# A change to a kernel

A Trainium2 kernel in raw Bass for eight cores. Each change is traced through the code before it is run; then its result is given, and at the end why.

## The inputs

From the reference program:

~~~python
D_MODEL = 1024
BATCH = 8
SEQ = 2048
DEPTH = 4
GRID_W = 64
CTX_LEN = 256
N_MIXERS = 3
Q_BLOCK = 128
ROPE_THETA = 10000.0
LN_EPS = 1e-5
RMS_EPS = 1e-6
NEG_INF = -1e30
A_HEADS = 8
A_KV_HEADS = 2
A_HEAD_DIM = 128
B_HEADS = 16
B_KV_HEADS = 4
B_HEAD_DIM = 64
WINDOW = 128
C_HEADS = 8
C_HEAD_DIM = 64
N_GROUPS = 4
EXPERTS_PER_GROUP = 8
EXPERT_FF = 512
TOP_K = 2
N_A = (DEPTH + 2) // 3
N_B = (DEPTH + 1) // 3
N_C = DEPTH // 3
DEEPNORM_ALPHA = (2.0 * DEPTH) ** 0.25
DEEPNORM_BETA = (8.0 * DEPTH) ** -0.25
kernel_name = 'hybrid_diffusion_backbone'
def setup_inputs(seed: int = 0) -> dict:
    key = jax.random.key(seed)
    ks = iter(jax.random.split(key, 32))
    D = D_MODEL
    def nrm(shape, scale):
        return jax.random.normal(next(ks), shape, jnp.float32) * scale
    a_qkv = (A_HEADS + 2 * A_KV_HEADS) * A_HEAD_DIM
    b_qkv = (B_HEADS + 2 * B_KV_HEADS) * B_HEAD_DIM
    c_qkv = 3 * 2 * C_HEADS * C_HEAD_DIM
    n_exp = N_GROUPS * EXPERTS_PER_GROUP
    return {
        'x': nrm((BATCH, SEQ, D), 1.0),
        'c': nrm((BATCH, D), 1.0),
        'ctx': nrm((BATCH, CTX_LEN, D), 1.0),
        'c_ctx': nrm((D,), 1.0),
        'w_mod': nrm((DEPTH, D, 6 * D), 0.5 * D ** -0.5),
        'b_mod': nrm((DEPTH, 6 * D), 0.02),
        'ln_gain': 1.0 + nrm((DEPTH, 2, D), 0.02),
        'ln_bias': nrm((DEPTH, 2, D), 0.02),
        'a_w_qkv': nrm((N_A, D, a_qkv), D ** -0.5),
        'a_q_gain': 1.0 + nrm((N_A, A_HEAD_DIM), 0.02),
        'a_k_gain': 1.0 + nrm((N_A, A_HEAD_DIM), 0.02),
        'a_w_o': nrm((N_A, A_HEADS * A_HEAD_DIM, D), DEEPNORM_BETA * (A_HEADS * A_HEAD_DIM) ** -0.5),
        'b_w_qkv': nrm((N_B, D, b_qkv), D ** -0.5),
        'b_sink': nrm((N_B, B_HEADS), 0.5),
        'b_w_o': nrm((N_B, B_HEADS * B_HEAD_DIM, D), DEEPNORM_BETA * (B_HEADS * B_HEAD_DIM) ** -0.5),
        'c_w_qkv': nrm((N_C, D, c_qkv), D ** -0.5),
        'c_lam_q1': nrm((N_C, C_HEAD_DIM), 0.1),
        'c_lam_k1': nrm((N_C, C_HEAD_DIM), 0.1),
        'c_lam_q2': nrm((N_C, C_HEAD_DIM), 0.1),
        'c_lam_k2': nrm((N_C, C_HEAD_DIM), 0.1),
        'c_subln_gain': 1.0 + nrm((N_C, 2 * C_HEAD_DIM), 0.02),
        'c_w_o': nrm((N_C, 2 * C_HEADS * C_HEAD_DIM, D), DEEPNORM_BETA * (2 * C_HEADS * C_HEAD_DIM) ** -0.5),
        'moe_w_group': nrm((DEPTH, D, N_GROUPS), D ** -0.5),
        'moe_b_group': nrm((DEPTH, N_GROUPS), 0.01),
        'moe_w_expert': nrm((DEPTH, D, n_exp), D ** -0.5),
        'moe_b_expert': nrm((DEPTH, n_exp), 0.01),
        'moe_w_gate': nrm((DEPTH, N_GROUPS, EXPERTS_PER_GROUP, D, EXPERT_FF), D ** -0.5),
        'moe_w_up': nrm((DEPTH, N_GROUPS, EXPERTS_PER_GROUP, D, EXPERT_FF), D ** -0.5),
        'moe_w_down': nrm((DEPTH, N_GROUPS, EXPERTS_PER_GROUP, EXPERT_FF, D), DEEPNORM_BETA * EXPERT_FF ** -0.5),
    }
~~~

## The kernel

This version passes the check below. Parts that the changes do not touch are left out, as marked.

~~~python
# ... lines 1 to 4 stand in the diff
import concourse.mybir as mybir
from concourse.bass_utils import run_bass_kernel_spmd
F32 = mybir.dt.float32
BF16 = mybir.dt.bfloat16
I32 = mybir.dt.int32
AF = mybir.ActivationFunctionType
ALU = mybir.AluOpType
AX = mybir.AxisListType
D = 1024
SEQ = 2048
NCTX = 256
NT = SEQ + NCTX
NTILE = NT // 128
DEPTH = 4
ALPHA = (2.0 * DEPTH) ** 0.25
# ... lines 20 to 23 left out
DMA_RING = 8
RING_OF = {"conv": 3}
def ring_len(name):
# ... lines 27 to 37 stand in the diff
        self.dma = dma
        self.sig = 0
        self.dsem = None
        self.dval = 0
        self.idx = idx
        self.bg = False
class Prog:
    ENGS = ("pe", "act", "dve", "pool", "sp")
    def __init__(self, nc):
        self.nc = nc
        self.ops = []
        self.last_w = {}
        self.readers = {}
# ... lines 51 to 56 stand in the diff
            lw = self.last_w.get(b)
            if lw is not None:
                deps.add(lw)
        for b in w:
            lw = self.last_w.get(b)
            if lw is not None:
                deps.add(lw)
            for x in self.readers.get(b, ()):
                deps.add(x)
        if eng in self.bar:
            deps |= self.bar.pop(eng)
        idx = len(self.ops)
# ... lines 69 to 74 stand in the diff
            if len(h) >= rl:
                deps.add(h[-rl])
            h.append(idx)
        else:
            self.last_on[eng] = idx
        for b in r:
            self.readers.setdefault(b, []).append(idx)
        for b in w:
            self.last_w[b] = idx
            self.readers[b] = []
        self.ops.append(op)
        return idx
    def barrier(self):
        s = set(self.last_on.values())
        for h in self.dma_hist.values():
            s |= {d for d in h[-DMA_RING:] if not self.ops[d].bg}
        for e in self.ENGS:
            self.bar[e] = set(s) | self.bar.get(e, set())
    def pe(self, fn, r=(), w=()):
        return self.add("pe", fn, r, w)
    def act(self, fn, r=(), w=()):
        return self.add("act", fn, r, w)
    def dve(self, fn, r=(), w=()):
        return self.add("dve", fn, r, w)
    def pool(self, fn, r=(), w=()):
        return self.add("pool", fn, r, w)
    def dma(self, eng, fn, r=(), w=(), bg=False, ring=None):
        return self.add(eng, fn, r, w, dma=True, bg=bg, ring=ring)
    def emit(self):
        nc = self.nc
# ... lines 105 to 110 stand in the diff
                    continue
                if dop.eng == "pe" and op.eng == "pe" and not op.dma:
                    continue
                needed.add(d)
# ... lines 115 to 117 left out
        for op in ops:
            if op.dma:
                n = dcount[op.ring]
                dcount[op.ring] += 1
                rl = ring_len(op.ring)
                op.dsem = (op.ring, n % rl)
                op.dval = 16 * (n // rl + 1)
            else:
                last_compute[op.eng] = op.idx
        for e, i in last_compute.items():
            needed.add(i)
        for op in ops:
            if not op.dma and op.idx in needed:
                cnt[op.eng] += 1
                op.sig = cnt[op.eng]
        with contextlib.ExitStack() as es:
            csem = {e: es.enter_context(nc.semaphore("s_" + e)) for e in self.ENGS}
            dsem = {}
            for e in dcount:
                for k in range(min(ring_len(e), dcount[e])):
                    dsem[(e, k)] = es.enter_context(nc.semaphore("d_%s_%d" % (e, k)))
            block = es.enter_context(nc.Block())
# ... lines 140 to 168 stand in the diff
                            last = ((n - 1 - k) // rl) * rl + k
                            eng.wait_ge(dsem[(e, k)], 16 * (last // rl + 1))
            @block.tensor
            def _(eng):
                run("pe", eng)
            @block.scalar
            def _(eng):
                run("act", eng)
            @block.vector
            def _(eng):
                run("dve", eng)
            @block.gpsimd
            def _(eng):
                run("pool", eng)
            @block.sync
            def _(eng):
                run("sp", eng)
def _consts():
    ident = np.eye(128, dtype=np.float32)
# ... lines 188 to 197 left out
    def tab(hd):
# ... lines 199 to 204 left out
        for p in range(128):
# ... lines 206 to 209 left out
            ang = (pos * inv[f]).astype(np.float32)
            out[0, p] = np.cos(ang)
            out[1, p] = np.sin(ang)
        return out
    mask = np.zeros((128, 6, 512), np.float32)
    k = np.arange(128)[:, None]
    q = np.arange(512)[None, :]
    for ri in range(6):
        rel = ri - 1
        mask[:, ri, :] = (np.abs(q - rel * 128 - k) <= 128).astype(np.float32)
    aux = np.zeros((128, 384), np.float32)
    aux[:, 0:128] = np.arange(128)[None, :]
    aux[:, 128:256] = (np.arange(128)[:, None] < np.arange(128)[None, :])
    aux[:, 256] = np.arange(128)
    aux[:, 257] = np.arange(128) - 1
    aux[:, 264:296] = 32 - np.arange(32)[None, :]
# ... lines 226 to 232 stand in the diff
    "x": [SEQ, D], "c": [D], "ctx": [NCTX, D], "c_ctx": [D],
    "w_mod": [4, D, 6 * D], "b_mod": [4, 6 * D], "ln_gain": [4, 2, D], "ln_bias": [4, 2, D],
    "a_w_qkv": [2, D, 1536], "a_q_gain": [2, 128], "a_k_gain": [2, 128], "a_w_o": [2, D, D],
    "b_w_qkv": [1, D, 1536], "b_sink": [1, 16], "b_w_o": [1, D, D],
    "c_w_qkv": [1, D, 3072], "c_lam_q1": [1, 64], "c_lam_k1": [1, 64], "c_lam_q2": [1, 64], "c_lam_k2": [1, 64],
    "c_subln_gain": [1, 128], "c_w_o": [1, D, D],
    "moe_w_group": [4, D, 4], "moe_b_group": [4, 4], "moe_w_expert": [4, D, 32], "moe_b_expert": [4, 32],
    "moe_w_gate": [4, 4, 8, D, 512], "moe_w_up": [4, 4, 8, D, 512], "moe_w_down": [4, 4, 8, 512, D],
# ... lines 241 to 243 left out
def build_nc(n_layers=DEPTH):
    nc = bass.Bass("TRN2", target_bir_lowering=False)
    I = {k: nc.dram_tensor(k, v, F32, kind="ExternalInput").ap() for k, v in INPUT_SHAPES.items()}
    out = nc.dram_tensor("out", [SEQ, D], F32, kind="ExternalOutput").ap()
    xs = nc.dram_tensor("xs_scr", [NT, D], F32, kind="Internal").ap()
    md = nc.dram_tensor("md_scr", [4, 2, 6 * D], F32, kind="Internal").ap()
    hd_ = nc.dram_tensor("h_scr", [NT, D], BF16, kind="Internal").ap()
    ys = nc.dram_tensor("y_scr", [MAXB * 128, D], F32, kind="Internal").ap()
    wc = [nc.dram_tensor("wc_scr%d" % k, [32, 128, WSLOT], BF16, kind="Internal").ap() for k in range(n_layers)]
    base = [16512]
    def alloc(name, shape, dt, off=None):
        nbytes = int(np.prod(shape[1:])) * (2 if dt == BF16 else 4)
        if off is None:
            off = base[0]
            base[0] += (nbytes + 63) // 64 * 64
        return nc.alloc_sbuf_tensor_at(name, shape, dt, offset=off)
    identF = alloc("identF", [128, 128], F32)
    ones_bf = alloc("ones_bf", [128, 128], BF16)
    identB = alloc("identB", [128, 128], BF16)
# ... lines 263 to 269 left out
    lnp = alloc("lnp", [128, 2, D], F32)
    gb = alloc("gb", [128, 2, D], F32)
    wr = alloc("wr", [128, 8, 36], F32)
    brb = alloc("brb", [128, 36], F32)
    aux = alloc("aux", [128, 384], F32)
    ltri = alloc("ltri", [128, 128], BF16)
    dest = alloc("dest", [128, 2, NTILE], I32)
    wts = alloc("wts", [128, 2, NTILE], F32)
    lst = alloc("lst", [128, MAXB], I32)
    btab = alloc("btab", [1, 68, 4], I32)
    rscr = alloc("rscr", [128, 32], F32)
# ... lines 281 to 287 stand in the diff
    cosT = alloc("cosT", [128, SEQ], F32, W0 + 42 * KB)
    sinT = alloc("sinT", [128, SEQ], F32, W0 + 50 * KB)
    lamv = alloc("lamv", [128, 4, 64], F32, W0 + 66 * KB)
# ... lines 291 to 298 stand in the diff
    wring = [alloc("wring%d" % i, [128, 8, 128], BF16, M0 + 2 * KB * i) for i in range(4)]
    w_o = alloc("w_o", [128, 8, D], BF16, M0)
    hF = [alloc("hF%d" % i, [128, D], F32, W0 + 72 * KB + 4 * KB * i) for i in range(2)]
    hB = [alloc("hB%d" % i, [128, 8, 128], BF16, W0 + 80 * KB + 2 * KB * i) for i in range(2)]
    Lall = alloc("Lall", [128, NTILE, 36], F32, M0 + 28 * KB)
    xg = [alloc("xg%d" % i, [128, D], BF16, M0 + 2 * KB * i) for i in range(4)]
# ... lines 305 to 308 left out
    yo = [alloc("yo%d" % i, [128, D], F32, M0 + 20 * KB + 4 * KB * i) for i in range(2)]
    rA = [alloc("rA%d" % i, [128, NTILE, 32], F32, M0 + 2304 * i) for i in range(6)]
    rB = [alloc("rB%d" % i, [128, NTILE], F32, M0 + 6 * 2304 + 128 * i) for i in range(16)]
    rC = [alloc("rC%d" % i, [128, 32, NTILE], F32, M0 + 16 * KB + 2304 * i) for i in range(2)]
    rI = [alloc("rI%d" % i, [128, 2, NTILE], I32, M0 + 21 * KB + 256 * i) for i in range(4)]
# ... lines 314 to 319 stand in the diff
    S = [alloc("S%d" % i, [128, 512], F32, M0 + 18 * KB + 2 * KB * i) for i in range(5)]
    hTf = alloc("hTf", [128, 8, 128], F32, M0 + 18 * KB + 2 * KB * 3)
    qz = alloc("qz", [128, 2, 512], BF16, M0 + 18 * KB + 2 * KB * 4)
    Bs = [alloc("B%d" % i, [128, 512], BF16, M0 + 28 * KB + KB * i) for i in range(4)]
    xt = [alloc("xt%d" % i, [128, D], F32, M0 + 32 * KB + 4 * KB * i) for i in range(2)]
    end = M0 + 40 * KB
    assert end <= 229344, end
    wm = [alloc("wm%d" % i, [128, 8, 512], F32, W0 + 16 * KB * i) for i in range(2)]
    m_sb = alloc("m_sb", [2, 6 * D], F32, W0 + 32 * KB)
    bm = alloc("bm", [2, 6 * D], F32, W0 + 56 * KB)
    ps = [nc.alloc_psum_tensor("ps%d" % i, [128, 512], F32) for i in range(8)]
    PS = ["ps%d" % i for i in range(8)]
    P = Prog(nc)
    P.dma("sp", lambda e: e.dma_start(out=identF[:], in_=I["k_ident"]), w=["identF"])
# ... lines 334 to 337 left out
    P.dma("sp", lambda e: e.dma_start(out=aux[:], in_=I["k_aux"]), w=["aux"])
    P.dma("pool", lambda e: e.dma_start(out=ltri[:], in_=I["k_aux"][:, 128:256]), w=["ltri"])
    P.dma("pool", lambda e: e.dma_start(out=identB[:], in_=I["k_ident"]), w=["identB"])
# ... lines 341 to 384 left out
    def layer_norm_tile(src, dst, nm_src, nm_dst):
        st6 = rscr[:, 0:12].rearrange("p (a b) -> p a b", a=2)
        mv = rscr[:, 12:14]
        for h in range(2):
            P.dve(lambda e, h=h: e.bn_stats(out=st6[:, h, :], in_=src[:, h * 512:(h + 1) * 512]), r=[nm_src], w=["st6"])
        P.dve(lambda e: e.bn_aggr(out=mv, in_=rscr[:, 0:12]), r=["st6"], w=["mv"])
        P.act(lambda e: e.activation(out=rscr[:, 14:15], in_=rscr[:, 13:14], func=AF.Ln, bias=small[:, 0:1], scale=1.0),
              r=["mv", "small"], w=["sd"])
        P.act(lambda e: e.activation(out=rscr[:, 15:16], in_=rscr[:, 14:15], func=AF.Exp, scale=-0.5), r=["sd"], w=["rstd"])
        P.dve(lambda e: e.tensor_scalar(out=rscr[:, 16:17], in0=rscr[:, 12:13], scalar1=rscr[:, 15:16], scalar2=-1.0,
                                        op0=ALU.mult, op1=ALU.mult), r=["mv", "rstd"], w=["nb"])
        P.act(lambda e: e.activation(out=dst, in_=src, func=AF.Identity, scale=rscr[:, 15:16], bias=rscr[:, 16:17]),
              r=[nm_src, "rstd", "nb"], w=[nm_dst])
        P.pool(lambda e: e.tensor_tensor(out=dst, in0=dst, in1=lnp[:, 0, :], op=ALU.mult), r=[nm_dst, "lnp"], w=[nm_dst])
        P.pool(lambda e: e.tensor_tensor(out=dst, in0=dst, in1=lnp[:, 1, :], op=ALU.add), r=[nm_dst, "lnp"], w=[nm_dst])
    def build_hT_tile(src, nm_src, t, sc_slot, sh_slot, pb2):
# ... lines 401 to 405 left out
        for c in range(8):
# ... lines 407 to 409 left out
            if c % 2 == 0:
                P.act(lambda e, pin=pin, dst=dst, c=c: e.activation(out=dst, in_=pin, func=AF.Identity,
                                                                    scale=modT[:, sc_slot, c:c + 1],
# ... lines 413 to 427 left out
    def conv_one():
        i, ex, q = cvq.pop(0)
        src = wsrc_of(i)[q][ex]
        P.dma("pool", lambda e: e.dma_start(out=wc[i][ex][:, q * 4096:(q + 1) * 4096], in_=src), w=["wc_%d_%d" % (i, ex)], bg=True, ring="conv")
# ... lines 432 to 441 left out
    def gather_tile(t):
        k = t % 4
        for q in range(2):
            P.dma("pool", lambda e, q=q: e.indirect_dma_start(
# ... lines 446 to 468 stand in the diff
    def layer(i):
        kind, jj = i % 3, i // 3
        last = (i == DEPTH - 1)
        need_ctx = not last
        n_tok_tiles = NTILE if need_ctx else 16
# ... lines 474 to 476 left out
        scale = hd ** -0.5
# ... lines 478 to 483 left out
        def p1a_a(t):
            conv_time(i, 5.0 if i == 0 else 9.0)
            s = t % 2
            if i == 0:
                src_d = I["x"][t * 128:(t + 1) * 128, :] if t < 16 else I["ctx"][(t - 16) * 128:(t - 15) * 128, :]
# ... lines 489 to 495 stand in the diff
            s = t % 2
            lat = t < 16
            build_hT_tile(xt[s][:], "xt%d" % s, t, 1 if lat else 3, 0 if lat else 2, 2 * (t % 2))
        for t in range(NTILE + 1):
            if t < NTILE:
# ... lines 501 to 504 left out
        P.dma("sp", lambda e: e.dma_start(out=cosT[:], in_=tabd[0]), w=["cosT"])
        P.dma("sp", lambda e: e.dma_start(out=sinT[:], in_=tabd[1]), w=["sinT"])
        if kind == 0:
            P.dma("sp", lambda e: e.dma_start(out=small[:, 2:3], in_=I["a_q_gain"][jj].rearrange("(p o) -> p o", o=1)), w=["small"])
            P.dma("sp", lambda e: e.dma_start(out=small[:, 3:4], in_=I["a_k_gain"][jj].rearrange("(p o) -> p o", o=1)), w=["small"])
# ... lines 510 to 513 left out
        else:
            lam_init = 0.8 - 0.6 * math.exp(-0.3 * i)
            for q_, nm in enumerate(["c_lam_q1", "c_lam_k1", "c_lam_q2", "c_lam_k2"]):
                bcast_row(lambda c0, w_, q_=q_: lamv[:, q_, c0:c0 + w_], 64, I[nm][0, :], ["lamv"])
# ... lines 518 to 521 left out
            P.act(lambda e: e.activation(out=small[:, 4:6], in_=small[:, 4:6], func=AF.Exp), r=["small"], w=["small"])
            P.dve(lambda e: e.tensor_tensor(out=small[:, 6:7], in0=small[:, 5:6], in1=small[:, 4:5], op=ALU.subtract), r=["small"], w=["small"])
            P.dve(lambda e: e.tensor_scalar(out=small[:, 6:7], in0=small[:, 6:7], scalar1=-lam_init, scalar2=None, op0=ALU.add),
                  r=["small"], w=["small"])
            P.dma("sp", lambda e: e.dma_start(out=small[:, 7:8], in_=I["c_subln_gain"][0].rearrange("(p o) -> p o", o=1)), w=["small"])
            P.dve(lambda e: e.tensor_scalar(out=small[:, 7:8], in0=small[:, 7:8], scalar1=1.0 - lam_init, scalar2=None, op0=ALU.mult),
                  r=["small"], w=["small"])
        sidx = [0]
        bidx = [0]
        if kind != 0:
            P.pool(lambda e: e.memset(qz[64:128, 0, :], 0.0), w=["S4"])
            P.pool(lambda e: e.memset(qz[0:64, 1, :], 0.0), w=["S4"])
        def fill_qz(src_lo, src_hi, n, rnames):
            if src_lo is not None:
                P.dve(lambda e: e.tensor_copy(out=qz[0:64, 0, 0:n], in_=src_lo), r=rnames, w=["S4"])
            if src_hi is not None:
# ... lines 538 to 622 left out
        for g in range(2):
# ... lines 624 to 651 left out
            for t in range(NTILE):
                pv, pvn = ps[6 + t % 2], PS[6 + t % 2]
# ... lines 654 to 669 left out
            def attend(q_aps, k_fn, v_fn, qnames, t0, n, kcs, out_fn, sink_h=None, kmask=None, krange=None):
                nm = len(q_aps)
# ... lines 672 to 701 left out
                def pv(ki, kc, m):
# ... lines 703 to 827 left out
        def p3_a(t):
# ... lines 829 to 833 left out
            else:
                src_d = xs[t * 128:(t + 1) * 128, :]
            P.dma("sp", lambda e, s=s, src_d=src_d: e.dma_start(out=xt[s][:], in_=src_d), r=["xs_%d" % t], w=["xt%d" % s])
# ... lines 837 to 839 left out
            for half in range(2):
                py, pyn = ps[half], PS[half]
                for c in range(8):
                    P.pe(lambda e, c=c, py=py, t=t, half=half: e.matmul(py[:], lhsT=qT[:, c, t * 128:(t + 1) * 128],
                                                                         rhs=w_o[:, c, half * 512:(half + 1) * 512],
                                                                         start=(c == 0), stop=(c == 7)),
                         r=["w_o"] + qn, w=[pyn])
# ... lines 847 to 870 stand in the diff
                  r=["hF%d" % k], w=["hB%d" % k])
            P.dma("sp", lambda e: e.dma_start(out=hd_[t * 128:(t + 1) * 128, :], in_=hB[k][:].rearrange("p c k -> p (c k)")),
                  r=["hB%d" % k], w=["hd_%d" % t])
            pb2 = 2 + 2 * k
            for c in range(8):
                pb = ps[pb2 + c // 4]
                P.pe(lambda e, c=c, pb=pb: e.transpose(out=pb[:, (c % 4) * 128:(c % 4 + 1) * 128],
                                                       in_=hF[k][:, c * 128:(c + 1) * 128], identity=identF[:]),
                     r=["hF%d" % k, "identF"], w=[PS[pb2 + c // 4]])
            P.dve(lambda e: e.tensor_copy(out=hTf[:, 0:4, :], in_=ps[pb2][:].rearrange("p (c n) -> p c n", c=4)),
                  r=[PS[pb2]], w=["hTf_0"])
            P.act(lambda e: e.activation(out=hTf[:, 4:8, :], in_=ps[pb2 + 1][:].rearrange("p (c n) -> p c n", c=4), func=AF.Identity),
                  r=[PS[pb2 + 1]], w=["hTf_1"])
            pr, prn = ps[6 + k], PS[6 + k]
# ... lines 885 to 892 stand in the diff
                p3_a(t)
            if 1 <= t < n_tok_tiles + 1:
                p3_ln(t - 1)
            if t >= 2:
                p3_b(t - 2)
        P.barrier()
# ... lines 899 to 915 stand in the diff
        R = ["rt"]
        def dv(fn, r=(), w=()):
            P.dve(fn, r=R + list(r), w=R + list(w))
        def tt(out, a, b, op, r=(), w=()):
            dv(lambda e: e.tensor_tensor(out=out, in0=a, in1=b, op=op), r, w)
        def red(out, a, op):
            dv(lambda e: e.tensor_reduce(out=out, in_=a, axis=AX.X, op=op))
# ... lines 923 to 932 left out
        tt(g2, g2, row3(aux[:, 296:300], 4), ALU.mult, r=["aux"])
# ... lines 934 to 942 left out
        for one, mx in ((one1, m1), (one2, m2)):
# ... lines 944 to 967 left out
        ne, nb_, cend, bb, one_, e0, e1, e2 = [x[:] for x in rE]
# ... lines 969 to 978 left out
        tt(Pre, Pre, Rk, ALU.add, r=["Rk"])
        for q, one in enumerate((one1, one2)):
# ... lines 981 to 988 left out
        dv(lambda e: e.tensor_copy(out=qf, in_=q_i))
        dv(lambda e: e.tensor_copy(out=rf, in_=r_i))
        for q in range(2):
            tk = slice(q * NTILE, q * NTILE + T)
            dv(lambda e, q=q, tk=tk: e.tensor_tensor(out=ohq[:, tk, :], in0=row3(aux[:, 0:MAXB], MAXB), in1=b3(qf[:, q, :], MAXB), op=ALU.is_equal), r=["aux"])
            dv(lambda e, q=q, tk=tk: e.tensor_scalar(out=ohx[:, tk, 0, :], in0=ohq[:, tk, :], scalar1=aux[:, 256:257], scalar2=None, op0=ALU.mult), r=["aux"])
            dv(lambda e, q=q, tk=tk: e.tensor_tensor(out=ohx[:, tk, 1, :], in0=ohq[:, tk, :], in1=b3(aux[:, 300:300 + T], MAXB), op=ALU.mult), r=["aux"])
            dv(lambda e, q=q, tk=tk: e.tensor_tensor(out=ohr[:, tk, :], in0=row3(aux[:, 0:128], 128), in1=b3(rf[:, q, :], 128), op=ALU.is_equal),
               r=["aux"], w=["oh%d" % q])
        n_ = 0
        for q in range(2):
            for t in range(T):
                P.pe(lambda e, q=q, t=t, n_=n_: e.matmul(ps[4][:, 0:2 * MAXB], lhsT=ohr[:, q * NTILE + t, :],
                                                         rhs=ohx[:, q * NTILE + t, :, :].rearrange("p a b -> p (a b)"),
# ... lines 1003 to 1005 left out
        tab = rC[1][:].rearrange("p a b -> p (a b)")
        for k, col in ((0, 256), (1, 257)):
            dv(lambda e, k=k, col=col: e.tensor_scalar(out=e0, in0=cend, scalar1=aux[:, col:col + 1], scalar2=None, op0=ALU.is_le), r=["aux"])
# ... lines 1009 to 1024 stand in the diff
                                            in1=rC[0][:].rearrange("p a b -> p (a b)")[:, 0:MAXB], op0=ALU.mult, op1=ALU.add), r=[PS[4]], w=["lst"])
        P.dve(lambda e: e.tensor_reduce(out=gsum, in_=g3, axis=AX.X, op=ALU.add), r=["gx"] + R, w=R)
        dv(lambda e: e.reciprocal(out=gsum, in_=gsum))
        dv(lambda e: e.tensor_scalar(out=B[7], in0=B[6], scalar1=1.0, scalar2=None, op0=ALU.add), r=["dx"])
        dv(lambda e: e.reciprocal(out=B[7], in_=B[7]))
# ... lines 1030 to 1032 left out
    def moe(NB, li):
        preg = {}
        i_of = [li]
        def free_vals(e, vals):
            vc = e.get_value_cache()
            for x in vals:
                h = vc.lookup(x)
                if h is not None:
                    e.free_register(h.val)
        def drop(e, v, k):
            a = v + k if k else v
            free_vals(e, ([a] if k else []) + [a * 2, a * 2 + WBASE])
        def dmm(e, out_ap, lhsT, v, k, start, stop):
            ins = e.matmul(out_ap, lhsT=lhsT, rhs=wbuf[:, bass.ds(v + k, 512)], start=start, stop=stop)
            drop(e, v, k)
            return ins
        def gath(j):
# ... lines 1050 to 1080 stand in the diff
                    def f(e, q=q, c=c, pb=pb):
                        if q == 0 and c == 0:
                            if "p" not in preg:
                                preg["p"] = [e.alloc_register("ws%d_%d" % (z, li)) for z in range(3)]
                                preg["pv"] = {}
                            r = preg["p"][j % 3]
# ... lines 1087 to 1093 stand in the diff
            P.act(lambda e: e.activation(out=sil[x][:], in_=ps[x][:], func=AF.Silu), r=[PS[x]], w=["sil%d" % x])
            P.dve(lambda e: e.tensor_tensor(out=hid[x][:], in0=sil[x][:].rearrange("p (k c) -> p c k", c=4),
                                            in1=ps[2 + x][:].rearrange("p (k c) -> p c k", c=4), op=ALU.mult),
                  r=["sil%d" % x, PS[2 + x]], w=["hid%d" % x])
        def stC(j):
            x = j % 2
            pt = ps[7][:].bitcast(BF16)
            for c in range(4):
                P.pe(lambda e, c=c: e.transpose(out=pt[:, c * 128:(c + 1) * 128], in_=hid[x][:, c, :], identity=identB[:]),
                     r=["hid%d" % x, "identB"], w=[PS[7]])
            P.dve(lambda e: e.tensor_copy(out=hidT[x][:].rearrange("p c n -> p (c n)"), in_=pt[:, 0:512]), r=[PS[7]], w=["hidT%d" % x])
        def stD(j):
            x = j % 2
            for half in range(2):
                pb, pn = ps[4 + half], PS[4 + half]
                for c in range(4):
                    def f(e, c=c, pb=pb, half=half):
                        v = preg["pv"][j % 3]
                        return dmm(e, pb[:], hidT[x][:, c, :], v, 8192 + c * 1024 + half * 512, c == 0, c == 3)
                    P.pe(f, r=["hidT%d" % x, "Bk%d" % j], w=[pn])
# ... lines 1114 to 1141 stand in the diff
    return nc
_CONSTS = None
def kernel(**inputs):
    global _CONSTS
    if _CONSTS is None:
# ... lines 1147 to 1149 left out
    for k, shp in INPUT_SHAPES.items():
        if k in ("x", "c", "ctx"):
            continue
        src = _CONSTS[k] if k.startswith("k_") else inputs[k]
        shared[k] = np.ascontiguousarray(np.asarray(src, dtype=np.float32)).reshape(shp)
    in_maps = []
    for b in range(8):
        m = dict(shared)
        m["x"] = np.ascontiguousarray(np.asarray(inputs["x"][b], dtype=np.float32))
        m["c"] = np.ascontiguousarray(np.asarray(inputs["c"][b], dtype=np.float32))
        m["ctx"] = np.ascontiguousarray(np.asarray(inputs["ctx"][b], dtype=np.float32))
# ... lines 1161 to 1163 left out
~~~

## The check

Each version is built for the chip and then run in the instruction-level simulator with its race detector on. The run must end, and the outputs must be finite and agree with the reference within bounds. A version can fail by a data race, a semaphore race, a deadlock, NaN or inf, wrong values, a read of memory that it has not written, or a refusal by the build. The simulator fills memory that was never written with NaN and refuses most reads of bytes that still belong to an earlier tile.

## Change 1, to the kernel above

~~~diff
--- before.py
+++ after.py
@@ -1,4 +1,5 @@
 import contextlib
+import itertools
 import math
 import numpy as np
 import concourse.bass as bass
@@ -27,11 +28,13 @@
     return RING_OF.get(name, DMA_RING)
 MAXB = 67
 WSLOT = 12288
+NSLOT = 5
 CONV_US = 9.5
 class _Op:
-    __slots__ = ("eng", "fn", "deps", "dma", "sig", "dsem", "dval", "idx", "bg", "ring")
+    __slots__ = ("eng", "fn", "deps", "dma", "sig", "dsem", "dval", "idx", "bg", "ring", "reg")
     def __init__(self, eng, fn, deps, dma, idx, ring):
         self.ring = ring
+        self.reg = None
         self.eng = eng
         self.fn = fn
         self.deps = deps
@@ -51,6 +54,7 @@
         self.dma_hist = {}
         self.last_on = {}
         self.bar = {}
+        self.cur = None
     def add(self, eng, fn, r=(), w=(), dma=False, bg=False, ring=None):
         deps = set()
         for b in r:
@@ -69,6 +73,7 @@
         ring = ring or eng
         op = _Op(eng, fn, deps, dma, idx, ring)
         op.bg = bg
+        op.reg = self.cur
         if dma:
             h = self.dma_hist.setdefault(ring, [])
             rl = ring_len(ring)
@@ -105,6 +110,8 @@
         ops = self.ops
         needed = set()
         for op in ops:
+            if op.reg is not None:
+                needed.add(op.reg[3])
             for d in op.deps:
                 dop = ops[d]
                 if dop.dma:
@@ -140,29 +147,63 @@
             by_eng = {e: [op for op in ops if op.eng == e] for e in self.ENGS}
             def run(engname, eng):
                 waited = {}
-                for op in by_eng[engname]:
-                    for d in sorted(op.deps):
+                held = {}
+                def waits(deps, known):
+                    for d in sorted(deps):
                         dop = ops[d]
                         if dop.dma:
                             sem, val, key = dsem[dop.dsem], dop.dval, ("d",) + dop.dsem
                         else:
-                            if dop.eng == "pe" and engname == "pe" and not op.dma:
-                                continue
                             sem, val, key = csem[dop.eng], dop.sig, ("c", dop.eng)
-                        if waited.get(key, 0) >= val:
+                        if known.get(key, 0) >= val:
                             continue
-                        waited[key] = val
+                        known[key] = val
                         eng.wait_ge(sem, val)
+                def one(op, known):
+                    waits([d for d in op.deps if ops[d].dma or op.dma or not (ops[d].eng == "pe" and engname == "pe")], known)
                     ins = op.fn(eng)
                     if op.dma:
                         ins.then_inc(dsem[op.dsem], 16)
                     elif op.sig:
                         ins.then_inc(csem[engname], 1)
+                for region, grp in itertools.groupby(by_eng[engname], key=lambda o: o.reg):
+                    grp = list(grp)
+                    if region is None:
+                        for op in grp:
+                            one(op, waited)
+                        continue
+                    tag, need, ap, writer = region
+                    if held.get("tag") != tag:
+                        if "r" in held:
+                            eng.free_register(held["v"].val)
+                            eng.free_register(held["r"])
+                        held["tag"] = tag
+                        held["r"] = eng.alloc_register("nb_%s" % tag)
+                        waits([writer], waited)
+                        eng.reg_load(held["r"], ap)
+                        held["v"] = eng.snap(held["r"], min_val=0, max_val=MAXB)
+                    known = dict(waited)
+                    with eng.If(held["v"] > need):
+                        for op in grp:
+                            one(op, known)
+                    with eng.Else():
+                        sigs = [op.sig for op in grp if not op.dma and op.sig]
+                        if sigs:
+                            if sigs[0] > 1:
+                                eng.wait_ge(csem[engname], sigs[0] - 1)
+                            eng.sem_inc(csem[engname], len(sigs))
+                        for op in grp:
+                            if op.dma and not op.ring.startswith("gx"):
+                                if op.dval > 16:
+                                    eng.wait_ge(dsem[op.dsem], op.dval - 16)
+                                eng.sem_inc(dsem[op.dsem], 16)
                 if engname == "sp":
                     for e in self.ENGS:
                         if cnt[e] > 0 and e != "sp":
                             eng.wait_ge(csem[e], cnt[e])
                     for e in dcount:
+                        if e.startswith("gx"):
+                            continue
                         n = dcount[e]
                         rl = ring_len(e)
                         for k in range(min(rl, n)):
@@ -226,7 +267,7 @@
     aux[:, 296:300] = 4 - np.arange(4)[None, :]
     aux[:, 300:318] = np.arange(18)[None, :]
     aux[:, 320:338] = 128 * np.arange(18)[None, :]
-    aux[:, 340:350] = 3 * np.arange(1, 11)[None, :]
+    aux[:, 340:350] = NSLOT * np.arange(1, 11)[None, :]
     return {"k_aux": aux, "k_ident": ident, "k_rt128": rmat(128), "k_rt64": rmat(64), "k_tabA": tab(128), "k_tabB": tab(64),
             "k_mask": mask}
 INPUT_SHAPES = {
@@ -281,7 +322,6 @@
     onesF = alloc("onesF", [1, 128], F32)
     W0 = base[0]
     KB = 1024
-    acc = alloc("acc", [128, NTILE, D], F32, W0)
     kT = alloc("kT", [128, 4, NT], BF16, W0)
     Vb = alloc("Vb", [128, NTILE, 512], BF16, W0 + 18 * KB)
     maskb = alloc("maskb", [128, 6, 512], BF16, W0 + 36 * KB)
@@ -291,8 +331,10 @@
     wv = alloc("wv", [128, 8, 512], BF16, W0 + 58 * KB)
     hT = alloc("hT", [128, 8, NT], BF16, W0 + 72 * KB)
     qT = alloc("qT", [128, 8, NT], BF16, W0 + 108 * KB)
-    wbuf = alloc("wbuf", [128, 3 * WSLOT], BF16, W0 + 72 * KB)
-    WBASE = W0 + 72 * KB
+    wbuf = alloc("wbuf", [128, NSLOT * WSLOT], BF16, W0)
+    WBASE = W0
+    cx = [alloc("cx%d" % i, [128, D], F32, W0 + 4 * KB * i) for i in range(4)]
+    xr = [alloc("xr%d" % i, [128, D], F32, W0 + 92 * KB + 4 * KB * i) for i in range(4)]
     yg = alloc("yg", [128, 4, 2, D], F32, W0 + 108 * KB)
     hrow = alloc("hrow", [128, 2, D], F32, W0 + 84 * KB)
     M0 = W0 + 144 * KB
@@ -314,6 +356,7 @@
     rE = [alloc("rE%d" % i, [128, 32], F32, M0 + 22 * KB + 128 * i) for i in range(8)]
     bM = alloc("bM", [128, NTILE, 32], BF16, M0 + 23 * KB)
     rG = alloc("rG", [128, 5, NTILE, 4], F32, M0 + 24 * KB + 512)
+    assert NSLOT * WSLOT * 2 <= 120 * KB
     ohr = alloc("ohr", [128, 2 * NTILE, 128], BF16, W0 + 120 * KB)
     ohq = alloc("ohq", [128, 2 * NTILE, MAXB], BF16, W0 + 120 * KB + 9216)
     ohx = alloc("ohx", [128, 2 * NTILE, 2, MAXB], BF16, W0 + 120 * KB + 9216 + 4864)
@@ -446,23 +489,27 @@
                 out=yg[:, k, q, :], out_offset=None, in_=ys,
                 in_offset=bass.IndirectOffsetOnAxis(ap=dest[:, q, t:t + 1], axis=0)),
                 r=["dest"] + ["ys_%d" % b for b in range(nblk[0])], w=["yg%d" % k])
+    def load_x1(t):
+        P.dma("sp", lambda e: e.dma_start(out=cx[t % 4][:], in_=xs[t * 128:(t + 1) * 128, :]), r=["xs_%d" % t], w=["cx%d" % (t % 4)])
     def combine_tile(t):
         k = t % 4
         row = 0 if t < 16 else 1
         if t == 0:
             for u in range(3):
                 gather_tile(u)
+                load_x1(u)
         if t + 3 < comb_tiles[0]:
             gather_tile(t + 3)
+            load_x1(t + 3)
         y0, y1 = yg[:, k, 0, :], yg[:, k, 1, :]
-        nm = "yg%d" % k
+        nm, xn = "yg%d" % k, "cx%d" % k
         P.dve(lambda e: e.tensor_scalar(out=y0, in0=y0, scalar1=wts[:, 0, t:t + 1], scalar2=None, op0=ALU.mult),
               r=[nm, "wts"], w=[nm])
         P.dve(lambda e: e.scalar_tensor_tensor(out=y0, in0=y1, scalar=wts[:, 1, t:t + 1], in1=y0, op0=ALU.mult, op1=ALU.add),
               r=[nm, "wts"], w=[nm])
         P.dve(lambda e: e.tensor_tensor(out=y0, in0=y0, in1=gb[:, row, :], op=ALU.mult), r=[nm, "gb"], w=[nm])
-        P.dve(lambda e: e.tensor_tensor(out=acc[:, t, :], in0=acc[:, t, :], in1=y0, op=ALU.add),
-              r=[nm, "acc_%d" % t], w=["acc_%d" % t])
+        P.dve(lambda e: e.scalar_tensor_tensor(out=cx[k][:], in0=cx[k][:], scalar=ALPHA, in1=y0, op0=ALU.mult, op1=ALU.add),
+              r=[nm, xn], w=[xn])
     comb_tiles = [0]
     P.dve(lambda e: e.memset(small[:, 0:1], LN_EPS), w=["small"])
     P.dve(lambda e: e.memset(small[:, 1:2], RMS_EPS), w=["small"])
@@ -489,7 +536,7 @@
                 P.dma("sp", lambda e, s=s, src_d=src_d: e.dma_start(out=xt[s][:], in_=src_d), w=["xt%d" % s])
             else:
                 combine_tile(t)
-                layer_norm_tile(acc[:, t, :], xt[s][:], "acc_%d" % t, "xt%d" % s)
+                layer_norm_tile(cx[t % 4][:], xt[s][:], "cx%d" % (t % 4), "xt%d" % s)
                 P.dma("sp", lambda e, s=s, t=t: e.dma_start(out=xs[t * 128:(t + 1) * 128, :], in_=xt[s][:]),
                       r=["xt%d" % s], w=["xs_%d" % t])
         def p1a_b(t):
@@ -847,24 +894,30 @@
                 tb, tbn = S[half], "S%d" % half
                 P.dve(lambda e, tb=tb, py=py, half=half, lat=lat: e.tensor_tensor(out=tb[:], in0=py[:], in1=gb[:, 0 if lat else 1, half * 512:(half + 1) * 512],
                                                                                    op=ALU.mult), r=[pyn, "gb"], w=[tbn])
-                P.dve(lambda e, tb=tb, t=t, half=half, s=s: e.scalar_tensor_tensor(out=acc[:, t, half * 512:(half + 1) * 512],
+                P.dve(lambda e, tb=tb, t=t, half=half, s=s: e.scalar_tensor_tensor(out=xr[t % 4][:, half * 512:(half + 1) * 512],
                                                                                     in0=xt[s][:, half * 512:(half + 1) * 512], scalar=ALPHA,
                                                                                     in1=tb[:], op0=ALU.mult, op1=ALU.add),
-                      r=[tbn, "xt%d" % s], w=["acc_%d" % t])
+                      r=[tbn, "xt%d" % s], w=["xr%d" % (t % 4)])
         def p3_ln(t):
-            layer_norm_tile(acc[:, t, :], acc[:, t, :], "acc_%d" % t, "acc_%d" % t)
+            nm = "xr%d" % (t % 4)
+            layer_norm_tile(xr[t % 4][:], xr[t % 4][:], nm, nm)
+            P.dma("sp", lambda e: e.dma_start(out=xs[t * 128:(t + 1) * 128, :], in_=xr[t % 4][:]), r=[nm], w=["xs_%d" % t])
         def load_hrow(row):
             for q, v in ((0, 4), (1, 3)):
                 P.dma("sp", lambda e, q=q, v=v: e.dma_start(
                     out=hrow[:, q, :], in_=md[i][row, v * D:(v + 1) * D].rearrange("(o n) -> o n", o=1).broadcast_to([128, D])),
                     r=["md%d" % i], w=["hrow"])
+        def load_static(ex):
+            P.dma("sp", lambda e: e.dma_start(out=wbuf[:, ex * WSLOT:(ex + 1) * WSLOT], in_=wc[i][ex]), r=["wc_%d_%d" % (i, ex)], w=["Ws%d" % ex], bg=True, ring="wld")
         load_hrow(0)
+        for ex in range(3):
+            load_static(ex)
         def p3_b(t):
             k = t % 2
             if t == 16:
                 load_hrow(1)
-            P.dve(lambda e: e.scalar_tensor_tensor(out=hF[k][:], in0=hrow[:, 0, :], scalar=1.0, in1=acc[:, t, :], op0=ALU.add, op1=ALU.mult),
-                  r=["hrow", "acc_%d" % t], w=["hF%d" % k])
+            P.dve(lambda e: e.scalar_tensor_tensor(out=hF[k][:], in0=hrow[:, 0, :], scalar=1.0, in1=xr[t % 4][:], op0=ALU.add, op1=ALU.mult),
+                  r=["hrow", "xr%d" % (t % 4)], w=["hF%d" % k])
             P.dve(lambda e: e.tensor_tensor(out=hF[k][:], in0=hF[k][:], in1=hrow[:, 1, :], op=ALU.add),
                   r=["hrow", "hF%d" % k], w=["hF%d" % k])
             P.act(lambda e: e.activation(out=hB[k][:], in_=hF[k][:].rearrange("p (k c) -> p c k", c=8), func=AF.Identity),
@@ -885,8 +938,6 @@
             for c in range(8):
                 P.pe(lambda e, c=c, pr=pr: e.matmul(pr[:, 0:36], lhsT=hTf[:, c, :], rhs=wr[:, c, :], start=(c == 0), stop=(c == 7)),
                      r=["hTf_%d" % (c // 4), "wr"], w=[prn])
-            P.act(lambda e: e.activation(out=acc[:, t, :], in_=acc[:, t, :], func=AF.Identity, scale=ALPHA),
-                  r=["acc_%d" % t], w=["acc_%d" % t])
             P.dve(lambda e: e.tensor_tensor(out=Lall[:, t, :], in0=pr[:, 0:36], in1=brb[:], op=ALU.add), r=[prn, "brb"], w=["Lall"])
         for t in range(n_tok_tiles + 2):
             if t < n_tok_tiles:
@@ -899,17 +950,15 @@
         NB = MAXB if need_ctx else 63
         nblk[0] = NB
         comb_tiles[0] = n_tok_tiles
-        def load_static(ex):
-            P.dma("sp", lambda e: e.dma_start(out=wbuf[:, ex * WSLOT:(ex + 1) * WSLOT], in_=wc[i][ex]), r=["wc_%d_%d" % (i, ex)], w=["Ws%d" % ex], bg=True, ring="wld")
         conv_flush(i)
-        load_static(0)
-        load_static(1)
+        load_static(3)
+        load_static(4)
         load_gate(i, 5)
         load_ln(i, 1)
         route(n_tok_tiles, NB)
-        load_static(2)
         moe(NB, i)
         P.barrier()
+    btw = [None]
     def route(T, NB):
         A = [x[:, 0:T, :] for x in rA]
         B = [x[:, 0:T] for x in rB]
@@ -1009,16 +1058,17 @@
             red(tab[:, k:k + 1], e0, ALU.add)
         dv(lambda e: e.tensor_scalar(out=tab[:, 0:2], in0=tab[:, 0:2], scalar1=31.0, scalar2=None, op0=ALU.min))
         tt(tab[:, 4:5], tab[:, 0:1], tab[:, 1:2], ALU.is_gt)
-        dv(lambda e: e.tensor_scalar(out=tab[:, 5:6], in0=tab[:, 0:1], scalar1=3.0, scalar2=None, op0=ALU.is_ge))
+        dv(lambda e: e.tensor_scalar(out=tab[:, 5:6], in0=tab[:, 0:1], scalar1=float(NSLOT), scalar2=None, op0=ALU.is_ge))
         tt(tab[:, 1:2], tab[:, 4:5], tab[:, 5:6], ALU.mult)
         dv(lambda e: e.tensor_scalar(out=tab[:, 8:18], in0=aux[:, 340:350], scalar1=tab[:, 0:1], scalar2=None, op0=ALU.is_le), r=["aux"])
         red(tab[:, 6:7], tab[:, 8:18], ALU.add)
-        dv(lambda e: e.scalar_tensor_tensor(out=tab[:, 2:3], in0=tab[:, 6:7], scalar=-3.0, in1=tab[:, 0:1], op0=ALU.mult, op1=ALU.add))
+        dv(lambda e: e.scalar_tensor_tensor(out=tab[:, 2:3], in0=tab[:, 6:7], scalar=-float(NSLOT), in1=tab[:, 0:1], op0=ALU.mult, op1=ALU.add))
         dv(lambda e: e.tensor_scalar(out=tab[:, 2:3], in0=tab[:, 2:3], scalar1=float(WSLOT), scalar2=None, op0=ALU.mult), w=["tab"])
-        for k in range(3):
+        dv(lambda e: e.tensor_copy(out=tab[:, 3:4], in_=cend[:, 31:32]), w=["tab"])
+        for k in range(4):
             P.pe(lambda e, k=k: e.matmul(ps[5][0:1, k * 128:(k + 1) * 128], lhsT=tab[:, k:k + 1], rhs=identF[:], start=True, stop=True),
                  r=["tab", "identF"], w=[PS[5]])
-        P.act(lambda e: e.activation(out=btab[0:1, :, 0:3].rearrange("o b k -> o k b"), in_=ps[5][0:1, 0:384].rearrange("o (k b) -> o k b", k=3)[:, :, 0:68],
+        btw[0] = P.act(lambda e: e.activation(out=btab[0:1, :, 0:4].rearrange("o b k -> o k b"), in_=ps[5][0:1, 0:512].rearrange("o (k b) -> o k b", k=4)[:, :, 0:68],
                                      func=AF.Identity), r=[PS[5]], w=["btab"])
         dv(lambda e: e.tensor_copy(out=rC[0][:].rearrange("p a b -> p (a b)")[:, 0:MAXB], in_=ps[4][:, 0:MAXB]), r=[PS[4]])
         dv(lambda e: e.scalar_tensor_tensor(out=lst[:], in0=ps[4][:, MAXB:2 * MAXB], scalar=128.0,
@@ -1050,31 +1100,31 @@
             k = j % 4
             P.dma("pool", lambda e: e.indirect_dma_start(out=xg[k][:], out_offset=None, in_=hd_,
                                                          in_offset=bass.IndirectOffsetOnAxis(ap=lst[:, j:j + 1], axis=0)),
-                  r=["lst"] + ["hd_%d" % t for t in range(comb_tiles[0])], w=["xg%d" % k])
+                  r=["lst"] + ["hd_%d" % t for t in range(comb_tiles[0])], w=["xg%d_%d" % (li, k)], bg=True, ring="gx%d" % li)
         def wload(j):
             def go(e):
                 if "r" not in preg:
                     preg["r"] = [e.alloc_register("wl%d_%d" % (z, li)) for z in range(3)]
                 e.reg_load(preg["r"], btab[0:1, j, 0:3])
                 ve, vf, vs = (e.snap(preg["r"][0], min_val=0, max_val=31), e.snap(preg["r"][1], min_val=0, max_val=1),
-                              e.snap(preg["r"][2], min_val=0, max_val=2 * WSLOT))
+                              e.snap(preg["r"][2], min_val=0, max_val=(NSLOT - 1) * WSLOT))
                 src = wc[li][bass.ds(ve, 1)].rearrange("o p n -> (o p) n")
                 ins = e.dma_start(out=wbuf[:, bass.ds(vs, WSLOT)], in_=src, cond=vf)
                 drop(e, vs, 0)
                 x = src.offset
                 free_vals(e, [x, x * vf, x * vf + vf, x * vf + vf + -1, (x * vf + vf + -1) * 2, ve, vf, vs])
                 return ins
-            P.dma("sp", go, r=["btab"] + ["wc_%d_%d" % (li, ex) for ex in range(32)], w=["Wt%d" % j, "Bk%d" % (j - 3)], bg=True, ring="wld")
+            P.dma("sp", go, r=["btab"] + ["wc_%d_%d" % (li, ex) for ex in range(32)], w=["Wt%d" % j, "Bk%d" % (j - NSLOT)], bg=True, ring="wld")
         def stA(j):
             k, x = j % 4, j % 2
             for c in range(8):
                 P.pe(lambda e, c=c: e.transpose(out=ps[6][:].bitcast(BF16)[:, c * 128:(c + 1) * 128], in_=xg[k][:, c * 128:(c + 1) * 128], identity=identB[:]),
-                     r=["xg%d" % k, "identB"], w=[PS[6]])
+                     r=["xg%d_%d" % (li, k), "identB"], w=[PS[6]])
             src = ps[6][:].bitcast(BF16)
             P.act(lambda e: e.activation(out=xT[x][:].rearrange("p c n -> p (c n)"), in_=src, func=AF.Identity), r=[PS[6]], w=["xT%d" % x])
         def stB(j):
             x = j % 2
-            deps = ["Ws0"] + (["Ws1", "Ws2"] if j >= 1 else []) + (["Wt%d" % j] if j >= 3 else [])
+            deps = ["Ws%d" % ex for ex in range(min(j + 1, NSLOT))] + (["Wt%d" % j] if j >= NSLOT else [])
             for q in range(2):
                 pb, pn = ps[2 * q + x], PS[2 * q + x]
                 for c in range(8):
@@ -1087,7 +1137,7 @@
                             if j % 3 in preg["pv"]:
                                 e.free_register(preg["pv"][j % 3].val)
                             e.reg_load(r, btab[0:1, j, 2:3])
-                            preg["pv"][j % 3] = e.snap(r, min_val=0, max_val=2 * WSLOT)
+                            preg["pv"][j % 3] = e.snap(r, min_val=0, max_val=(NSLOT - 1) * WSLOT)
                         v = preg["pv"][j % 3]
                         return dmm(e, pb[:], xT[x][:, c, :], v, q * 4096 + c * 512, c == 0, c == 7)
                     P.pe(f, r=["xT%d" % x, "btab", "Bk%d" % j] + deps, w=[pn])
@@ -1114,28 +1164,33 @@
             P.act(lambda e: e.activation(out=yo[x][:, 0:512], in_=ps[4][:], func=AF.Identity), r=[PS[4]], w=["yo%d_0" % x])
             P.dve(lambda e: e.tensor_copy(out=yo[x][:, 512:1024], in_=ps[5][:]), r=[PS[5]], w=["yo%d_1" % x])
             P.dma("sp", lambda e: e.dma_start(out=ys[j * 128:(j + 1) * 128, :], in_=yo[x][:]), r=["yo%d_0" % x, "yo%d_1" % x], w=["ys_%d" % j])
+        minb = 2 * comb_tiles[0]
+        def at(blk, fn):
+            P.cur = (str(li), blk, btab[0:1, 0, 3:4], btw[0]) if blk >= minb else None
+            fn(blk)
         for j in range(4):
-            gath(j)
-        stA(0)
+            at(j, gath)
+        at(0, stA)
         for j in range(NB + 1):
             if j >= 1:
-                stC(j - 1)
+                at(j - 1, stC)
             if j + 1 < NB:
-                stA(j + 1)
+                at(j + 1, stA)
             if j < NB:
-                stB(j)
+                at(j, stB)
             if j >= 1:
-                stD(j - 1)
-            if 1 <= j and j + 2 < NB:
-                wload(j + 2)
+                at(j - 1, stD)
+            if 1 <= j and j - 1 + NSLOT < NB:
+                at(j - 1 + NSLOT, wload)
             if j + 4 < NB:
-                gath(j + 4)
+                at(j + 4, gath)
+        P.cur = None
     for i_ in range(n_layers):
         layer(i_)
     for t in range(16):
         s = t % 2
         combine_tile(t)
-        layer_norm_tile(acc[:, t, :], xt[s][:], "acc_%d" % t, "xt%d" % s)
+        layer_norm_tile(cx[t % 4][:], xt[s][:], "cx%d" % (t % 4), "xt%d" % s)
         P.dma("sp", lambda e, s=s, t=t: e.dma_start(out=out[t * 128:(t + 1) * 128, :], in_=xt[s][:]), r=["xt%d" % s], w=["out_%d" % t])
     with nc.allow_non_contiguous_dma(reason="small per-partition parameter loads"):
         P.emit()
~~~

### Trace

**Step 1. The hunks in order.**
- Imports and `_Op`/`Prog`: `itertools`, `NSLOT = 5`, and `op.reg` taken from `Prog.cur`.
- `emit`: ops carrying a `reg` are grouped into `eng.If(held["v"] > need)`. The `Else` arm raises the skipped ops' semaphores, except DMA rings whose name starts with `gx`. The final wait on `sp` skips `gx` too.
- `_consts`: the multiples become `NSLOT * k`.
- Allocation: `acc` goes. `wbuf` has 5 slots at `W0`, `cx` sits at `W0`, `xr` at `W0 + 92 KB`.
- Combine: `load_x1` reads `xs` into `cx[t % 4]`; `ALPHA` is applied there.
- p3: `xr` replaces `acc` and is stored to `xs`; static loads 0..2 move earlier.
- `route`: `tab` column 3 and a fourth matmul into `ps[5]`; `btw[0]` holds the writer of `btab`.
- `moe`: gathers move to ring `gx<li>` with `bg=True` and `xg<li>_<k>` names; `wload` looks 5 ahead; `at` sets `P.cur` for blocks at or above `minb`.

**Step 2. Space and overlaps.** `wbuf` is 5 * 12288 * 2 = 122880 bytes, exactly 120 KB, from `W0`; `ohr` begins at `W0 + 120 KB`. Slots 0..2 end at 72 KB, where `hF` begins. `xr` spans 92 to 108 KB and `hrow` 84 to 92 KB. Slots 3 and 4 (72 to 120 KB) load only after the `P.barrier()` following p3. Are `kT` and `Vb` dead when slots 0..2 load? The barrier, if any, before p3 stands in left-out lines. The old `acc` occupied the same 72 KB in p3, so the hazard is of the same kind, but the unseen line cannot be quoted.

**Step 3. Static loads before `conv_flush(i)`.** `load_static(0..2)` reads `wc_i_0..2`. Their order in `cvq` and the pace of `conv_time` are partly left out. In layer 0, p1a budgets 18 * 5.0 = 90 us, about 9 conversions at 9.5 us, which is 3 experts of 3 parts if the queue is expert-major. This stays open, and is not a certain fault.

**Step 4. `xs`, `xr`, `cx`.** p3_a reads `xs_t`; p3_ln stores `xr[t % 4]` with `w=["xs_%d" % t]`, so the earlier read is a dependency. `xr[0]` is rewritten at t = 4 by a DVE op with `w=["xr0"]`, after p3_b(0) and the store have read it. In combine, t = 0 loads 0, 1, 2 and then 3; t = 1 loads 4 into `cx[0]`, whose reader is the layer norm of tile 0, named `cx0`. The arithmetic matches the old scaling. Names close these accesses.

**Step 5. Block count.** `tab[:, 3:4]` takes `cend[:, 31:32]`, the total blocks. Four matmuls of 128 columns fill `ps[5]` to 512, exactly one bank; each is a single overwrite. The `btab` writer is put in `needed`, and `waits([writer], waited)` precedes `reg_load`. `minb` is 2 * 18 = 36 in layers 0..2 and 32 in layer 3. The assignments are 36 * 128 = 4608 over 32 experts; rounding each up gives between 36 and 67 blocks. Reaching 67 needs 31 experts that each leave a remainder of just one row.

**Step 6. Skipped compute and ordinary DMA.** For a skipped group with signals 101..103, `Else` waits for 100 and adds 3, so later waits are met in order. For a skipped `sp` DMA with `dval` 64, it waits for 48 and adds 16, so the slot's earlier DMA has landed. That agrees with the Trainium skill's DMA page, under which only the full 16 means all data landed. The barrier's last-op waits are therefore satisfiable on compute engines.

**Step 7. Skipped gathers: who waits on `gx`?** The arm reads `if op.dma and not op.ring.startswith("gx")`, so a skipped gather leaves its semaphore unraised. Candidate waiters:
- stA(j) reads `xg<li>_<k>` under the same block condition, so it is skipped too.
- gath(j) waits for gath(j - 8), which ran if j runs.
- The barrier drops `bg` ops, and the final `sp` wait drops `gx`.
- The next layer's gathers use other names and another ring.

These close. But the gather also declares `r=["lst"] + ["hd_%d" % t ...]`, and `add` appends every reader: `self.readers.setdefault(b, []).append(idx)`. No condition on `gx` stands there.

**Step 8. The readers of `hd_t`.** In layer 0, gath(0..66) become readers of `hd_0` to `hd_17`. In layer 1, p3_b(0) stores `hd_` with `w=["hd_%d" % t]`, and `for x in self.readers.get(b, ()): deps.add(x)` adds all 67 gathers. At emission `waits` takes any DMA dependency with `sem, val, key = dsem[dop.dsem], dop.dval, ...` and issues `eng.wait_ge(sem, val)`. `one` keeps every dependency where `ops[d].dma` holds.

Numbers: ring `gx0` has 8 slots. gath(66) is slot 66 % 8 = 2, with `dval` = 16 * (66 // 8 + 1) = 144. With, say, 52 blocks, gathers 0..51 run; slot 2 serves 2, 10, ..., 50, seven gathers, and reaches 112. SP in layer 1 waits for 144 on `d_gx0_2`. Nothing else increments that semaphore: `Else` on Pool omits it, and `gx1` is a different ring. The wait is never met.

Does something clear the readers first? Only a write named `hd_t` does, and that write is the waiter. `self.barrier` leaves `readers` alone. The same happens for `lst`: the route of layer 1 writes `w=["lst"]` on DVE and would wait for the same gathers.

**Step 9. Could no block be skipped?** Only a total of 67 in every one of layers 0, 1 and 2 avoids it. Random routing of 4608 rows gives roughly 52. Layer 0 alone, on any one core, suffices.

**Step 10. Remaining places.** `wload(j)` writes `Bk(j - 5)`, so it follows stB and stD of j - 5, both executed if j is. stB(j) waits for `Ws0..Ws4` and `Wt<j>`. The added semaphores number 4 * 8 = 32, small against the 256 on the core that the Trainium skill overview gives, of which some are reserved. Register handling inside `If` rests on builder behaviour not printed.

**Step 11. Weighing.** The open points (conversion order, registers inside `If`) are possibilities only. The `gx` wait is certain on every schedule once layer 0 skips a block: SP stops at the first `hd_` store of layer 1, and the engines depending on its DMAs stop behind it. The forecast is a hang.

Verdict before the run: it deadlocks (chance of passing: 5 in 100).

### Result

The version deadlocked.

~~~text
DeadlockException: Deadlock detected!
simulate(): machine quiescent with 5 timeline(s) still parked — deadlock:
  The program has branches, so an instruction said to be still to come may never run.
  Core 0: SP is stuck at I-127770 (EventSemaphore): d_gx0_2 (Sem134) is 96 and must be >= 112. PL I-116867 (DMACopy, kernel.py:1101) would have added 16, but PL has gone past it and it hasn't run.
  Core 0: PE is stuck at I-21828 (EventSemaphore, just before kernel.py:930): s_dve (Sem102) is 1658 and must be >= 1667. DVE I-104659 (TensorScalarPtr, kernel.py:897) would add 1, but comes 2 instructions after I-104657, where DVE is stuck; 2957 more instructions would add to it.
  Core 0: PL is stuck at I-118122 (EventSemaphore, just before kernel.py:441): s_act (Sem101) is 2209 and must be >= 2212. ACT I-81716 (Activation, kernel.py:434) would add 1, but comes 1 instruction after I-81715, where ACT is stuck; 3940 more instructions would add to it.
  Core 0: DVE is stuck at I-104657 (EventSemaphore, just before kernel.py:897): d_sp_6 (Sem111) is 576 and must be >= 592. SP I-127791 (DMACopy, kernel.py:883) would add 16, but comes 21 instructions after I-127770, where SP is stuck; 76 more instructions would add to it.
  Core 0: ACT is stuck at I-81715 (EventSemaphore, just before kernel.py:434): s_dve (Sem102) is 1658 and must be >= 1664. DVE I-104659 (TensorScalarPtr, kernel.py:897) would add 1, but comes 2 instructions after I-104657, where DVE is stuck; 2957 more instructions would add to it.
~~~

## Trying a fix

Step 8 found this. `d_gx0_2` at 96 counts gathers 2, 10, ..., 42; the 112 belongs to gather 50, PL's passed I-116867, so SP stops before step 8's 144. Raising skipped `gx` counts in `Else` cures the `hd_` and `lst` waits together.

~~~diff
--- before.py
+++ after.py
@@ -194,5 +194,5 @@
                             eng.sem_inc(csem[engname], len(sigs))
                         for op in grp:
-                            if op.dma and not op.ring.startswith("gx"):
+                            if op.dma:
                                 if op.dval > 16:
                                     eng.wait_ge(dsem[op.dsem], op.dval - 16)
~~~

Each skipped gather now waits for its slot's earlier count and adds 16, as skipped `sp` DMAs already do; gather 50 lifts `d_gx0_2` from 96 to 112. That order also keeps older waits free of a semaphore race. No buffer or semaphore is added. Layers 1 to 3 and the values remain untested: the left-out conversion pace before the early `load_static` calls is the chief risk. A pass is likely. Chance of passing: 72 in 100.

The patched version stopped with an error in the simulator.

~~~text
RuntimeError: Attempt to update semaphore #134 d_gx0_2 but it's being used by a software dma
~~~

### A second try, on top of the first

The first try's cause stands, but its patch fell short. The message refuses an engine update of `d_gx0_2`, because Pool's software DMAs use that semaphore; the `Else` exemption for `gx` therefore has to stay. The remaining cure is that nothing outside a gather's block condition waits for it. `add` makes every gated gather a reader of `lst` and all `hd_t`, so layer 1's writers inherit its wait. A gather that runs is awaited by `stA` under the same condition. PE's later signal feeds `P.barrier()` after `moe`, which precedes those writers. Gated `gx` gathers can therefore stay out of `readers` without losing order. Their own waits, and the reader records of ungated gathers, which always run, remain. Doing this in `add` covers `hd_` and `lst` together.

~~~diff
--- before.py
+++ after.py
@@ -84,5 +84,6 @@
             self.last_on[eng] = idx
         for b in r:
-            self.readers.setdefault(b, []).append(idx)
+            if op.reg is None or not ring.startswith("gx"):
+                self.readers.setdefault(b, []).append(idx)
         for b in w:
             self.last_w[b] = idx
@@ -194,5 +195,5 @@
                             eng.sem_inc(csem[engname], len(sigs))
                         for op in grp:
-                            if op.dma:
+                            if op.dma and not op.ring.startswith("gx"):
                                 if op.dval > 16:
                                     eng.wait_ge(dsem[op.dsem], op.dval - 16)
~~~

After the patch, waits on gated gathers come only from gathers and `stA` under the same or a higher block number, so a skipped count is never needed. The PE chain through the barrier orders the rewrites of `hd_` and `lst`. No memory or semaphore is added. Layers 1 to 3 still have to show their values, and the early static loads still rest on left-out conversion pacing. A pass is likely. Chance of passing: 75 in 100.

The patched version passed the check.

The pass confirms the cause that both tries share; the patched version was not run on a chip. The patch cures the fault and gives up only `gx` edges that `stA` and the barrier cover. The first try's "Raising skipped `gx` counts in `Else` cures" is false: the simulator refused that update.

## Why change 1 failed

The rule comes from the code: a wait needs its increment on every path that reaches it, so an operation that may be skipped without raising its count may be awaited only under its own condition or one that implies it. Before the change the gathers ran unconditionally, so the same reader edges were always met. A chip would hang as well, since nothing raises that semaphore; the Trainium skill's hang page lists unsatisfiable semaphore waits.

The trace in hindsight. The forecast was right. Step 8 decided it, after step 7 asked who else waits on `gx`.

Step 8 names the wrong first wait: "SP in layer 1 waits for 144 on `d_gx0_2`". With its assumed 52 blocks, sorted dependencies stop SP earlier, at gather 52: slot 4, 96 reached, 112 needed.

Step 5 is false: "needs 31 experts that each leave a remainder of just one row". 67 blocks hold 8576 rows, 3968 of them padding, so the 32 last blocks need only hold 128 rows in total.

The message implies 50 blocks on core 0 in layer 0, near the estimate in step 9. Steps 2, 3 and 10 leaned on left-out lines or unprinted builder behaviour; the patched version clears those for the simulator only.

To carry over. When operations become conditional and the skip path does not raise their semaphores, list every later op that depends on them, including writers that inherit them as readers of a shared buffer, not only the consumers skipped with them.
